# A change to a kernel

A Trainium2 kernel in raw Bass. Each change is traced through the code before it is run; then its result is given, and at the end why.

## The inputs

From the reference program:

~~~python
D_MODEL = 1024
BATCH = 1
SEQ = 1024
DEPTH = 1
D_MIX = D_MODEL
A_HEADS = 8
A_HEAD_DIM = 64
D_A = A_HEADS * A_HEAD_DIM
B_GROUPS = 8
B_GROUP_DIM = 64
D_B = B_GROUPS * B_GROUP_DIM
D_IN = 2 * D_A + D_B
CHUNK = 128
N_EXPERTS = 64
TOP_K = 8
N_EXPERT_GROUPS = 8
TOPK_GROUPS = 4
D_EXPERT = 256
D_SHARED = 256
ROUTED_SCALE = 2.5
EXPERT_BLOCK = 128
EPS = 1e-6
kernel_name = "hybrid_sgu_fnet_moe_encoder"
_drawn_inputs = setup_inputs
def setup_inputs(seed: int = 0) -> dict:
    key = jax.random.key(seed)
    ks = jax.random.split(key, 22)
    f32 = jnp.float32
    L = DEPTH
    def nrm(k, shape, scale):
        return jax.random.normal(k, shape, f32) * scale
    return {
        "x": jax.random.normal(ks[0], (BATCH, SEQ, D_MODEL), f32),
        "norm1_g": 1.0 + nrm(ks[1], (L, D_MODEL), 0.01),
        "w_in": nrm(ks[2], (L, D_MODEL, D_IN), D_MODEL ** -0.5),
        "sgu_ln_g": 1.0 + nrm(ks[3], (L, D_A), 0.01),
        "sgu_ln_b": nrm(ks[4], (L, D_A), 0.02),
        "w_spatial": nrm(ks[5], (L, A_HEADS, CHUNK, CHUNK), CHUNK ** -0.5),
        "b_spatial": 1.0 + nrm(ks[6], (L, A_HEADS, CHUNK), 0.01),
        "out_norm_a_g": 1.0 + nrm(ks[7], (L, D_A), 0.01),
        "out_norm_b_g": 1.0 + nrm(ks[8], (L, D_B), 0.01),
        "w_out": nrm(ks[9], (L, D_MIX, D_MODEL), D_MIX ** -0.5),
        "norm2_g": 1.0 + nrm(ks[10], (L, D_MODEL), 0.01),
        "w_router": nrm(ks[11], (L, D_MODEL, N_EXPERTS), D_MODEL ** -0.5),
        "router_bias": nrm(ks[12], (L, N_EXPERTS), 0.01),
        "w_gate": nrm(ks[13], (L, N_EXPERTS, D_MODEL, D_EXPERT), D_MODEL ** -0.5),
        "w_up": nrm(ks[14], (L, N_EXPERTS, D_MODEL, D_EXPERT), D_MODEL ** -0.5),
        "w_down": nrm(ks[15], (L, N_EXPERTS, D_EXPERT, D_MODEL), D_EXPERT ** -0.5),
        "ws_gate": nrm(ks[16], (L, D_MODEL, D_SHARED), D_MODEL ** -0.5),
        "ws_up": nrm(ks[17], (L, D_MODEL, D_SHARED), D_MODEL ** -0.5),
        "ws_down": nrm(ks[18], (L, D_SHARED, D_MODEL), D_SHARED ** -0.5),
        "final_norm_g": 1.0 + nrm(ks[19], (D_MODEL,), 0.01),
    }
def setup_inputs(seed=0):
    import zlib
    import numpy as np
    out = dict(_drawn_inputs(seed))
    spreads = {}
    factors = {}
    for name, (base, spread) in spreads.items():
        noise = np.random.default_rng([zlib.crc32(name.encode()), seed]).standard_normal(out[name].shape)
        drawn = base * np.exp(spread * noise) if base else spread * noise
        out[name] = __import__('jax').numpy.asarray(drawn.astype(out[name].dtype))
    for name, factor in factors.items():
        out[name] = (out[name] * factor).astype(out[name].dtype)
    return out
~~~

## The kernel

This version passes the check below. Parts that the changes do not touch are left out, as marked.

~~~python
from contextlib import ExitStack
import concourse.bass as bass
from concourse import mybir
P = 128
D = 1024
S = 1024
NC = S // P
KD = D // P
DA = 512
NH = 8
HD = DA // NH
NE = 64
TOPK = 8
NG = 8
GE = NE // NG
TOPG = 4
F = 256
KF = F // P
# ... lines 19 to 21 left out
NITEM = (S * TOPK) // P + NE
TAB = NITEM + 8
GATED = D + NE
ROWS = S + P
FAR = 2048
BIG = 3.0e38
TURN = 3
GU_PARTS = 4
ALU = mybir.AluOpType
ACT = mybir.ActivationFunctionType
AX = mybir.AxisListType
F32 = mybir.dt.float32
BF16 = mybir.dt.bfloat16
F16 = mybir.dt.float16
F32R = mybir.dt.float32r
I32 = mybir.dt.int32
U32 = mybir.dt.uint32
R8 = 0.5 ** 0.5
def build(nc, x, g1, w_in, ln_g, ln_b, wsT, bsT, ga, gb, w_out, g2, w_router, rbias, wg, wu, wd,
          sg, su, sd, dft_pos, dft_ch, gf, out, hn_d, y_d):
    ctx = ExitStack()
    with ctx:
        top = [nc.sbuf_base]
        def place(name, shape, dt, at=None):
            size = 2 if dt in (BF16, F16) else 4
            n = size
            for s in shape[1:]:
                n *= s
            n = (n + 31) // 32 * 32
            if at is None:
                at = top[0]
                top[0] += n
            return nc.alloc_sbuf_tensor_at(name, shape, dt, offset=at)
        base0 = top[0] = (top[0] + 63) // 64 * 64
        KB = 1024
        X_AT = base0
        T_AT = X_AT + 32 * KB
        W_AT = T_AT + 32 * KB
        U_AT = W_AT + 48 * KB
        V_AT = U_AT + 16 * KB
        Z_AT = V_AT + 16 * KB
        S_AT = Z_AT + 16 * KB
        D_AT = S_AT + 8 * KB
        R_AT = D_AT + 8 * KB
        top[0] = R_AT + 12 * KB
        xh = place("xh", [P, NC, D], F32, X_AT)
        T = place("T", [P, KD, S], F32, T_AT)
# ... lines 69 to 79 left out
        U = place("U", [P, 8, 4, P], F32, W_AT + 32 * KB)
# ... lines 81 to 86 left out
        rows = place("rows", [P, 2, D], F32, S_AT)
        dt = place("dt", [P, 2, 4, P], F32, S_AT)
        V = place("V", [P, 2, 4, 2, P], F32, S_AT)
        hsT = place("hsT", [P, KF, S], F32, S_AT)
# ... lines 91 to 93 left out
        lng_row = place("lng_row", [P, DA], F32, R_AT + 4 * KB)
        lnb_row = place("lnb_row", [P, DA], F32, R_AT + 6 * KB)
# ... lines 96 to 104 stand in the diff
        raw_dn = place("raw_dn", [P, 2, KF, D], F32, Z_AT)
# ... lines 106 to 113 stand in the diff
        xTl = place("xTl", [P, KD, P], F32R, R_AT + 4 * KB)
        g2_row = place("g2_row", [P, D], F32)
        idx_all = place("idx_all", [P, TAB], I32, top[0] - 4 * KB)
        row_all = place("row_all", [P, TAB], I32, top[0] - 3 * KB)
        le = place("le", [P, 4, NE], F32, top[0] - 2 * KB)
        dch = place("dch", [P, 3, 2, P], F32)
        C_AT = top[0] - 3 * KB
        scores = place("scores", [P, NC, NE], F32, C_AT)
        mask = place("mask", [P, NC, NE], BF16, C_AT + 2 * KB)
        hs = place("hs", [P, F], F32, C_AT)
        hh = place("hh", [P, F], F32, C_AT + KB)
# ... lines 125 to 140 stand in the diff
        wr_sb = place("wr_sb", [P, KD, NE], F32)
        hTl = place("hTl", [P, KF, P], F32R, top[0] - 2 * KB)
        rb_row = place("rb_row", [P, NE], F32)
# ... lines 144 to 147 left out
        rs = place("rs", [P, 5, NC], F32)
# ... lines 149 to 151 left out
        gidxf = place("gidxf", [P, NC, TOPG], F32)
        gi = place("gi", [P, NG], F32)
        gm = place("gm", [P, NC, NG], F32)
# ... lines 155 to 158 left out
        nch = place("nch", [NE, 1 + MAXCH], F32)
# ... lines 160 to 174 stand in the diff
        def sem(name):
            return ctx.enter_context(nc.semaphore(name))
        s_x = [sem(f"x_in{c}") for c in range(NC)]
        s_wi = [sem(f"w_in_uv_in{k}") for k in range(KD)]
        s_g1, s_wib, s_small, s_dft = sem("g1_in"), sem("w_in_b_in"), sem("small_in"), sem("dft_in")
        s_wo_in, s_sh_in, s_sd_in, s_gf = sem("w_out_in"), sem("shared_in"), sem("shared_down_in"), sem("gf_in")
        s_lr, s_eps = sem("v_rstd"), sem("eps_added")
        s_cst, s_mk, s_info = sem("consts_ready"), sem("const_made"), sem("table_rows")
        s_sq, s_r1, s_xs, s_t1, s_t1a, s_t1d = (sem(n) for n in (
# ... lines 184 to 192 left out
        s_wo, s_hx, s_sq2, s_r2, s_hn, s_t3, s_t3a, s_t3d, s_rt, s_sc = (sem(n) for n in (
            "w_out_done", "h_ready", "sq2", "rstd2", "hn_rows", "hn_tr", "hn_evac_act", "hn_evac_dve", "router_done",
# ... lines 195 to 202 stand in the diff
        s_sc_col = sem("scatter_column")
        s_pick, s_table, s_idx, s_gt, s_gi = (sem(n) for n in (
            "pick_ready", "table_chunk_done", "index_tables", "gate_kept", "gather_column"))
        s_ga = [sem(f"rows_gathered{u}") for u in range(TURN)]
        s_tr, s_xa, s_xd, s_gu, s_si, s_h, s_ht, s_he = (sem(n) for n in (
            "x_tr", "xT_act", "xT_dve", "gate_up", "silu", "h_rows", "h_tr", "hT_ready"))
        s_dn, s_oa, s_turn = sem("down_done"), sem("out_act"), sem("pool_turn")
        s_add = [sem(f"rows_added{u}") for u in range(TURN)]
        s_gu_in = [sem(f"gate_up_in{i}") for i in range(2)]
        s_dn_in = [sem(f"down_in{i}") for i in range(2)]
# ... lines 213 to 219 stand in the diff
        hn_v = hn_d.rearrange("(c p) d -> c p d", p=P)
# ... lines 221 to 227 stand in the diff
            eng.dma_start(raw_gu[:, at, 1, :, :], wu[e].rearrange("(p k) f -> p k f", k=KD)).then_inc(s_gu_in[at], 16)
# ... lines 229 to 233 left out
        def turns(eng):
            return eng.value_load(ends[0:1, 0:1], min_val=NE // TURN, max_val=(NITEM + 1) // TURN)
        def last_turn(eng):
            return eng.value_load(ends[0:1, 1:2], min_val=NE // TURN - 1, max_val=(NITEM + 1) // TURN - 1)
        def last_item(eng):
            return eng.value_load(ends[0:1, 2:3], min_val=NE - 1, max_val=NITEM)
# ... lines 240 to 245 left out
        def _(sp):
# ... lines 247 to 256 left out
            for dst, src in ((lng_row[:, :], spread(ln_g, DA)), (lnb_row[:, :], spread(ln_b, DA)),
# ... lines 258 to 261 left out
                sp.dma_start(dst, src).then_inc(s_small, 16)
            sp.dma_start(w_in_sb[:, :, 2 * DA:], w_in_v[:, :, 2 * DA:]).then_inc(s_wib, 16)
# ... lines 264 to 270 stand in the diff
# ... lines 271 to 290 left out
            def load_next_gu(e, at):
                sp.wait_ge(s_hg, (e - 1) * GU_PARTS)
                sp.sem_inc(s_turn_sp, 1)
                sp.wait_ge(s_lg, (e - 1) * GU_PARTS)
                sp.sem_inc(s_turn_sp, 1)
                load_gu(sp, e, at)
# ... lines 297 to 302 left out
            def gu_landed(at, fills):
                sp.wait_ge(s_gu_in[at], fills * 32)
                sp.sem_inc(s_rg, 1)
# ... lines 306 to 318 stand in the diff
# ... lines 319 to 329 left out
# ... lines 330 to 347 stand in the diff
            def turn_rows(src, banks, count=KD):
                for k in range(count):
                    last = pe.transpose(ps[banks[k // 4]][:, (k % 4) * P:(k % 4 + 1) * P], src[:, k:D:KD], ident[:, :])
# ... lines 351 to 501 left out
            def s_gate_up(q, j):
                th, ft = q // 2, q % 2
                if q >= 2 and j == 0:
                    pe.wait_ge(s_hm, q - 1)
                for k in range(KD):
                    mm = pe.matmul(ps[2 * (q % 2) + j][:, :], sgu_w[:, j, k, ft * P:(ft + 1) * P],
                                   T[:, k, th * 512:(th + 1) * 512], start=(k == 0), stop=(k == KD - 1))
                if j == 1:
                    mm.then_inc(s_q, 1)
# ... lines 511 to 529 stand in the diff
                mm = pe.matmul(ps[4][:, d * NE:], ones[:, :], flat[:, 0:(NC - d) * NE], start=False, stop=True,
                               skip_group_check=True)
# ... lines 532 to 553 stand in the diff
            def gate_up(i, e, at):
                pe.wait_ge(s_hg, (e + 1) * GU_PARTS)
                pe.wait_ge(s_lg, (e + 1) * GU_PARTS)
                pe.wait_ge(s_xd, 2 * i + 2)
                for k in range(KD):
                    for x_, part in ((xTh, 0), (xTh, 1), (xTl, 0)):
                        mm = pe.matmul(ps[3][:, :], x_[:, k, :], w_gu[:, bass.ds(at, 1), part, :, k, :],
# ... lines 561 to 583 left out
            def item(i, u, turn, now, before):
                turn_item((u + 1) % TURN, turn + 1 if u + 1 < TURN else turn + 2)
                if before:
                    down(i - 1, *before, first=isinstance(i, int) and i == 1)
                after_this = expert(i + 1)
                turn_h(i)
                gate_up(i + 1, *after_this)
                return after_this
            def turn_of_items(turn, before):
                now = expert(turn * TURN)
# ... lines 594 to 603 stand in the diff
# ... lines 604 to 606 left out
            pe.wait_ge(s_y0, NC)
            turn_of_items(0, None)
            last = last_item(pe)
# ... lines 610 to 613 left out
        def _(act):
            def square(src, scale, norm, c, done):
                act.activation(junk[:, 0:src.shape[-1]], src, ACT.Square, scale=scale,
                               accum_out=ms[:, norm, c:c + 1]).then_inc(done, 1)
# ... lines 618 to 727 left out
            def split_dn(at):
                for k in range(KF):
                    act.activation(w_dn[:, bass.ds(at, 1), 0, k, :], raw_dn[:, bass.ds(at, 1), k, :],
                                   ACT.Copy).then_inc(s_hd, 1)
# ... lines 732 to 752 left out
            def item(i, u, turn, coming):
                ahead = expert(i + 2)
                silu(i)
                evac_xT(i + 1)
                with act.If(ahead[0] > 0):
                    act.wait_ge(s_rg, ahead[1] + 1)
                    split_gu(ahead[2], (0, 1))
                evac_h(i)
                if not (isinstance(i, int) and i == 0):
                    evac_out(i - 1, (u - 1) % TURN, turn if u else turn - 1)
                with act.If(ahead[0] > 0):
                    split_gu(ahead[2], (2, 3))
                with act.If(coming[0] > 0):
                    act.wait_ge(s_rd, coming[1] + 1)
                    split_dn(coming[2])
                return ahead
            def turn_of_items(turn):
                coming = expert(turn * TURN + 1)
                for u in range(TURN):
# ... lines 772 to 785 stand in the diff
            turn_of_items(0)
            last, turn = last_item(act), last_turn(act)
            with act.Fori(1, turns(act)) as t:
# ... lines 789 to 797 stand in the diff
# ... lines 798 to 872 left out
            for s0 in range(NC + 1):
# ... lines 874 to 879 left out
                if s0 >= 1:
# ... lines 881 to 886 left out
                    dv.tensor_tensor(w_out_rest[:, k, :], w_out_sb[:, k, :], w_out_high[k // 4][:, k % 4, :].bitcast(F32),
                                     ALU.subtract).then_inc(s_wol, 1)
            def rest_cat(c):
                dv.wait_ge(s_ch, c + 1)
                if c >= 2:
# ... lines 892 to 919 stand in the diff
                ins.then_inc(s_rv, 1)
                dv.wait_ge(s_rv, count[0])
            def many(instructions):
                for ins in instructions:
                    count[0] += 1
                    ins.then_inc(s_rv, 1)
                dv.wait_ge(s_rv, count[0])
            def shared_h(q):
                dv.wait_ge(s_ssi, q + 1)
                dv.tensor_tensor(hsT[:, q % 2, (q // 2) * 512:(q // 2 + 1) * 512], s_tmp[:, q % 2, :],
                                 ps[2 * (q % 2) + 1][:, :], ALU.mult).then_inc(s_hm, 1)
            def rest_gu(at, e, parts):
                for m in parts:
                    dv.wait_ge(s_hg, e * GU_PARTS + m + 1)
                    dv.tensor_tensor(gu_part(w_gu[:, :, 1, :, :, :], at, m), gu_part(raw_gu, at, m),
                                     gu_part(w_gu[:, :, 0, :, :, :], at, m).bitcast(F32), ALU.subtract).then_inc(s_lg, 1)
            def rest_dn(at, e):
                for k in range(KF):
# ... lines 938 to 962 stand in the diff
            step(dv.reciprocal(grec[:, :], gsum[:, :]))
            step(dv.tensor_scalar(grec[:, :], grec[:, :], RSCALE, None, ALU.mult))
            step(dv.tensor_tensor(rt_a[:, :, :], rt_a[:, :, :], grec[:, :, None].to_broadcast(wide), ALU.mult))
            dv.sem_inc(s_gates, 1)
# ... lines 967 to 986 left out
            step(dv.tensor_tensor(cols[:, 7:8], cols[:, 0:1], cols[:, 0:1], ALU.add))
            step(dv.tensor_tensor(cols[:, 1:2], cols[:, 7:8], cols[:, 6:7], ALU.add))
            dv.sem_inc(s_cols, 1)
            step(dv.tensor_scalar(ends[0:1, 0:1], ps[6][0:1, NE - 1:NE], 1.0, 1.0 / TURN, ALU.add, ALU.mult))
            many((dv.tensor_scalar(ends[0:1, 1:2], ends[0:1, 0:1], 1.0, None, ALU.subtract),
                  dv.tensor_scalar(ends[0:1, 2:3], ends[0:1, 0:1], float(TURN), 1.0, ALU.mult, ALU.subtract)))
            many((dv.memset(le[:, 3, 0:1], 0.0),
                  dv.tensor_scalar(le[:, 3, 1:NE], le[:, 2, 0:NE - 1], float(P), None, ALU.mult)))
            step(dv.scalar_tensor_tensor(out=rt_b[:, :, :], in0=ps[4][:, :].rearrange("p (c e) -> p c e", c=NC),
                                         scalar=1.0, in1=le[:, 3:4, :].to_broadcast(wide), op0=ALU.add, op1=ALU.add))
            step(dv.tensor_tensor(rt_b[:, :, :], rt_b[:, :, :], mask[:, :, :], ALU.mult))
            many(dv.max(slot8[:, c, :], rt_b[:, c, :]) for c in range(NC))
            step(dv.tensor_scalar(item_i[:, :, :], slot8[:, :, :], 1.0 / P, 0.5 + 0.5 / P, ALU.mult, ALU.subtract))
# ... lines 1000 to 1028 stand in the diff
                after(dv, s_ht, i)
                dv.scalar_tensor_tensor(out=hh[:, :], in0=hs[:, :], scalar=gate[:, u:u + 1],
                                        in1=ps[3][:, F:2 * F], op0=ALU.mult, op1=ALU.mult).then_inc(s_h, 1)
# ... lines 1032 to 1045 left out
            def item(i, u, coming):
                ahead = expert(i + 2)
                gated_h(i, u)
                rest_xT(i + 1)
                with dv.If(ahead[0] > 0):
                    rest_gu(ahead[2], ahead[1], (0, 1))
                rest_h(i)
                with dv.If(ahead[0] > 0):
                    rest_gu(ahead[2], ahead[1], (2, 3))
                with dv.If(coming[0] > 0):
                    rest_dn(coming[2], coming[1])
                return ahead
            def turn_of_items(turn):
                coming = expert(turn * TURN + 1)
                for u in range(TURN):
# ... lines 1061 to 1069 stand in the diff
            for c in range(NC):
                y0(c)
                if c < GU_PARTS:
                    rest_gu(1, 0, (c,))
# ... lines 1074 to 1079 stand in the diff
            with dv.Fori(1, turns(dv)) as t:
# ... lines 1081 to 1095 stand in the diff
            made = [0]
            def make(ins):
                made[0] += 1
                ins.then_inc(s_mk, 1)
# ... lines 1100 to 1125 left out
            def rstd(norm, c, squares, done):
                gp.wait_ge(squares, c + 1)
# ... lines 1128 to 1139 stand in the diff
                gp.wait_ge(s_ln, 3 * (c + 1))
                gp.tensor_tensor(v_sb[:, c, :], v_sb[:, c, :], lng_row[:, :], ALU.mult).then_inc(s_vp, 1)
                gp.wait_ge(s_vp, 2 * c + 1)
                gp.tensor_tensor(v_sb[:, c, :], v_sb[:, c, :], lnb_row[:, :], ALU.add).then_inc(s_vp, 1)
# ... lines 1144 to 1154 left out
# ... lines 1155 to 1161 stand in the diff
                gp.sem_inc(s_turn, 1)
# ... lines 1163 to 1165 left out
            def keep_gate(i, u):
                e = look(gp, 0, i, NE - 1)
                gp.wait_ge(s_tr, i + 1)
                after(gp, s_h, i - 2)
# ... lines 1170 to 1183 stand in the diff
                gp.sem_inc(s_turn, 1)
# ... lines 1185 to 1215 stand in the diff
# ... lines 1216 to 1232 left out
def kernel(**inputs):
# ... lines 1234 to 1243 left out
    order.insert(len(_INS), "final_norm_g")
# ... lines 1245 to 1251 stand in the diff
          h["final_norm_g"], out, hn_d, y_d)
    r = run(nc, [{"in_" + k: np.ascontiguousarray(a[k]) for k in order}], core_ids=[0])
    return r.results[0]["result"].reshape(1, S, D)
~~~

## The check

Each version is built for the chip and then run in the instruction-level simulator with its race detector on. The run must end, and the outputs must be finite and agree with the reference within bounds. A version can fail by a data race, a semaphore race, a deadlock, NaN or inf, wrong values, a read of memory that it has not written, or a refusal by the build. The simulator fills memory that was never written with NaN and refuses most reads of bytes that still belong to an earlier tile.

## Change 1, to the kernel above

~~~diff
--- before.py
+++ after.py
@@ -96,9 +96,9 @@
         ga_row = place("ga_row", [P, DA], F32, R_AT + 8 * KB)
         gb_row = place("gb_row", [P, DA], F32, R_AT + 10 * KB)
         pick = place("pick", [P, 2, TOPK, P], F16, R_AT)
-        hit = place("hit", [P, TOPK, TAB], F16, R_AT + 4 * KB)
+        rt_a = place("rt_a", [P, NC, NE], F32, R_AT + 4 * KB)
         mark = place("mark", [P, 2, TOPK, TAB], F16, R_AT + 6 * KB + 256)
-        count_row = place("count_row", [P, TAB], F32, R_AT + 10 * KB + 768)
+        count_row = place("count_row", [P, TAB], F16, R_AT + 10 * KB + 768)
         copy_row = place("copy_row", [P, TAB], F32, R_AT + 11 * KB + 320)
         token = place("token", [P, NC], F32, R_AT + 11 * KB + 896)
         raw_gu = place("raw_gu", [P, 2, 2, KD, F], F32, U_AT)
@@ -106,8 +106,6 @@
         w_gu = place("w_gu", [P, 2, 2, 2, KD, F], F32R, X_AT)
         w_dn = place("w_dn", [P, 2, 2, KF, D], F32R, W_AT)
         s_tmp = place("s_tmp", [P, 2, 512], F32, W_AT + 24 * KB)
-        rt_a = place("rt_a", [P, NC, NE], F32, W_AT + 28 * KB)
-        rt_b = place("rt_b", [P, NC, NE], F32, W_AT + 30 * KB)
         Xg = place("Xg", [P, TURN, GATED], F32, W_AT + 32 * KB)
         xTh = place("xTh", [P, KD, P], F32R, R_AT)
         ob = place("ob", [P, TURN, D], F32, S_AT)
@@ -125,16 +123,18 @@
         hTh = place("hTh", [P, KF, P], F32R, C_AT + 2 * KB)
         wsp = place("wsp", [P, NH, P], F32)
         M_AT = top[0] - 4 * KB
+        rt_b = place("rt_b", [P, NC, NE], F32, M_AT + KB)
         slot8 = place("slot8", [P, NC, TOPK], F32, M_AT)
         item_i = place("item_i", [P, NC, TOPK], I32, M_AT + 256)
         item8 = place("item8", [P, NC, TOPK], F32, M_AT + 512)
         place8 = place("place8", [P, NC, TOPK], F32, M_AT + 768)
-        m8 = place("m8", [P, NC, NG, 8], F32, M_AT)
-        geq = place("geq", [P, NC, NG, TOPG], F32, M_AT + 2 * KB)
-        gs = place("gs", [P, NC, NG], F32, M_AT + 3 * KB)
-        gtop = place("gtop", [P, NC, 8], F32, M_AT + 3 * KB + 256)
-        gidx = place("gidx", [P, NC, 8], U32, M_AT + 3 * KB + 512)
-        etop = place("etop", [P, NC, 8], F32, M_AT + 3 * KB + 768)
+        m8 = place("m8", [P, 2, NG, 8], F32, M_AT)
+        geq = place("geq", [P, 2, NG, TOPG], F32, M_AT + 512)
+        gs = place("gs", [P, NC, NG], F32, M_AT + 768)
+        gtop = place("gtop", [P, NC, 8], F32, M_AT + 3 * KB)
+        gidx = place("gidx", [P, NC, 8], U32, M_AT + 3 * KB + 256)
+        late_row = place("late_row", [P, TAB], F32, M_AT + 3 * KB)
+        etop = place("etop", [P, NC, 8], F32, M_AT + 3 * KB + 512)
         junk = place("junk", [P, D], BF16)
         bsp = place("bsp", [P, NH], F32)
         ident = place("ident", [P, P], F32)
@@ -160,15 +160,18 @@
         nchb = place("nchb", [NE, P], BF16)
         cols = place("cols", [P, 12], F32)
         tab = place("tab", [2, TAB], I32)
-        ends = place("ends", [1, 4], I32)
+        ends = place("ends", [P, 4], I32)
+        late = place("late", [P, 1], F32)
         mhalf = place("mhalf", [P, 1], F32)
         gate = place("gate", [P, TURN], F32)
         zero = place("zero", [P, P], F32)
         idxg = place("idxg", [P, TURN], I32)
         idxs = place("idxs", [P, TURN], I32)
         assert top[0] <= nc.sbuf_usable_end, (top[0], nc.sbuf_usable_end)
-        gf_row = place("gf_row", [P, D], F32, Z_AT)
-        yb_in = place("yb_in", [P, NC, D], F32, T_AT)
+        gf_row = place("gf_row", [P, D], F32, R_AT + 8 * KB)
+        ya_in = place("ya_in", [P, NC, D], F32, U_AT)
+        yb_in = [place("yb_in0", [P, NC // 2, D], F32, Z_AT), place("yb_in1", [P, NC // 2, D], F32, T_AT)]
+        yc_in = place("yc_in", [P, NC, D], F32, X_AT)
         ps = [ctx.enter_context(nc.psum_tensor(f"ps{i}", [P, 512], F32)) for i in range(6)]
         ps_out = ctx.enter_context(nc.psum_tensor("ps_out", [P, 1024], F32))
         ps += [ps_out[:, 0:512], ps_out[:, 512:1024]]
@@ -195,8 +198,9 @@
             "scores_ready"))
         s_woh, s_wol, s_ch, s_cl = (sem(n) for n in ("w_out_high", "w_out_rest", "cat_high", "cat_rest"))
         s_hst = [sem(f"hn_stored{i}") for i in range(2)]
-        s_q, s_ssi, s_hm, s_sdn, s_y0, s_yst = (sem(n) for n in (
-            "shared_gu", "shared_silu", "shared_h", "shared_down", "y0_ready", "y0_stored"))
+        s_q, s_ssi, s_hm, s_sdn, s_y0, s_dz = (sem(n) for n in (
+            "shared_gu", "shared_silu", "shared_h", "shared_down", "y0_ready", "dump_zeroed"))
+        s_yst = [sem("y0_stored_low"), sem("y0_stored_high")]
         s_mask, s_chunks, s_cols = sem("mask_ready"), sem("chunks_ready"), sem("item_cols_ready")
         s_rv, s_pm, s_tab = sem("routing_step"), sem("routing_matmul"), sem("tables_ready")
         s_gates, s_gst, s_zst = sem("gates_ready"), sem("gates_stored"), sem("second_copy_zeroed")
@@ -213,7 +217,7 @@
         s_rg, s_rd, s_turn_sp = sem("gate_up_landed"), sem("down_landed"), sem("sp_turn")
         s_hg, s_lg, s_hd, s_ld, s_hl = (sem(n) for n in ("gu_high", "gu_rest", "down_high", "down_rest", "hT_rest"))
         s_yl = [sem(f"y_in{c}") for c in range(NC)]
-        s_both = sem("copies_summed")
+        s_both, s_sum = sem("copies_summed"), sem("last_copy_summed")
         s_sqf, s_rf, s_of, s_ost = sem("sqf"), sem("rstdf"), sem("out_rows"), sem("out_stored")
         x_v = x.rearrange("(c p) d -> c p d", p=P)
         out_v = out.rearrange("(c p) d -> c p d", p=P)
@@ -221,7 +225,9 @@
         gates_v = hn_d.rearrange("(c p) d -> p c d", p=P)
         yv = y_d[0:ROWS, :].rearrange("(c p) d -> c p d", p=P)
         yv2 = y_d[ROWS:2 * ROWS, :].rearrange("(c p) d -> c p d", p=P)
-        y2_flat = y_d[ROWS:2 * ROWS, :].rearrange("(p r) (a f) -> p (r a) f", p=P, f=P)
+        yv3 = y_d[2 * ROWS:3 * ROWS, :].rearrange("(c p) d -> c p d", p=P)
+        y23_flat = y_d[ROWS:3 * ROWS, :].rearrange("(p r) (a f) -> p (r a) f", p=P, f=P)
+        dump_flat = y_d[S:ROWS, :].rearrange("p (a f) -> p a f", f=P)
         spread = lambda ap, n: ap.rearrange("(a n) -> a n", a=1).to_broadcast([P, n])
         def load_gu(eng, e, at):
             eng.dma_start(raw_gu[:, at, 0, :, :], wg[e].rearrange("(p k) f -> p k f", k=KD)).then_inc(s_gu_in[at], 16)
@@ -264,7 +270,8 @@
             for c in range(3, NC):
                 next_x(c)
             sp.wait_ge(s_cst, 1)
-            sp.dma_start(y2_flat, zero[:, None, :].to_broadcast([P, (ROWS // P) * KD, P])).then_inc(s_zst, 16)
+            sp.dma_start(dump_flat, zero[:, None, :].to_broadcast([P, KD, P])).then_inc(s_dz, 16)
+            sp.dma_start(y23_flat, zero[:, None, :].to_broadcast([P, 2 * (ROWS // P) * KD, P])).then_inc(s_zst, 16)
             sp.wait_ge(s_za, 2 * NC)
             for c in range(NC):
                 sp.dma_start(xh[:, c, :], x_v[c]).then_inc(s_x[c], 16)
@@ -306,13 +313,18 @@
             def dn_landed(at, fills):
                 sp.wait_ge(s_dn_in[at], fills * 16)
                 sp.sem_inc(s_rd, 1)
-            load_next_gu(2, 1)
             gu_landed(0, 1)
             dn_landed(1, 1)
-            for c in range(NC):
+            def store_y0(c):
                 sp.wait_ge(s_y0, c + 1)
-                sp.dma_start(yv[c], xh[:, c, :]).then_inc(s_yst, 16)
-            sp.dma_start(yv[NC], xh[:, 0, :]).then_inc(s_yst, 16)
+                sp.dma_start(yv[c], xh[:, c, :]).then_inc(s_yst[c // 4], 16)
+            store_y0(0)
+            store_y0(1)
+            load_next_gu(2, 1)
+            for c in range(2, NC):
+                store_y0(c)
+            sp.wait_ge(s_idx, 2)
+            sp.dma_start(gf_row[:, :], spread(gf, D)).then_inc(s_gf, 16)
             with sp.Fori(1, NE // 2 - 1) as t:
                 load_next_gu(t * 2 + 1, 0)
                 gu_landed(1, t + 1)
@@ -330,18 +342,36 @@
             load_next_dn(NE - 1, 0)
             dn_landed(1, NE // 2)
             dn_landed(0, NE // 2)
+            sp.wait_ge(s_hg, NE * GU_PARTS)
+            sp.sem_inc(s_turn_sp, 1)
+            sp.wait_ge(s_lg, NE * GU_PARTS)
+            sp.sem_inc(s_turn_sp, 1)
+            sp.wait_ge(s_hd, NE * KF)
+            sp.sem_inc(s_turn_sp, 1)
+            sp.wait_ge(s_ld, NE * KF)
+            sp.sem_inc(s_turn_sp, 1)
+            before_last = last_turn(sp)
+            for u in range(TURN):
+                sp.wait_ge(s_add[u], before_last * 16)
+                sp.sem_inc(s_turn_sp, 1)
+            for c in range(NC):
+                sp.dma_start(ya_in[:, c, :], yv[c]).then_inc(s_yl[c], 16)
+                if c < NC // 2:
+                    sp.dma_start(yb_in[0][:, c, :], yv2[c]).then_inc(s_yl[c], 16)
+            last = last_item(sp)
+            sp.wait_ge(s_gu, last + 1)
+            sp.sem_inc(s_turn_sp, 1)
+            for c in range(NC // 2, NC):
+                sp.dma_start(yb_in[1][:, c - NC // 2, :], yv2[c]).then_inc(s_yl[c], 16)
             n = turns(sp)
             for u in range(TURN):
                 sp.wait_ge(s_add[u], n * 16)
                 sp.sem_inc(s_turn_sp, 1)
             for c in range(NC):
-                sp.dma_start(xh[:, c, :], yv[c]).then_inc(s_yl[c], 16)
-                sp.dma_start(yb_in[:, c, :], yv2[c]).then_inc(s_yl[c], 16)
-                if c == 0:
-                    sp.dma_start(gf_row[:, :], spread(gf, D)).then_inc(s_gf, 16)
+                sp.dma_start(yc_in[:, c, :], yv3[c]).then_inc(s_yl[c], 16)
             for c in range(NC):
                 sp.wait_ge(s_of, c + 1)
-                sp.dma_start(out_v[c], xh[:, c, :]).then_inc(s_ost, 16)
+                sp.dma_start(out_v[c], ya_in[:, c, :]).then_inc(s_ost, 16)
             sp.wait_ge(s_ost, 16 * NC)
         @block.tensor
         def _(pe):
@@ -511,19 +541,24 @@
             def s_down(c):
                 if c >= 2:
                     pe.wait_ge(s_y0, c - 1)
-                for half in range(2):
+                for half, bank in enumerate(((0, 4), (6, 7))[c % 2]):
                     for k in range(KF):
-                        mm = pe.matmul(ps[4 + 2 * (c % 2) + half][:, :], hsT[:, k, c * P:(c + 1) * P],
+                        mm = pe.matmul(ps[bank][:, :], hsT[:, k, c * P:(c + 1) * P],
                                        sd_w[:, k, half * 512:(half + 1) * 512], start=(k == 0), stop=(k == KF - 1))
                 mm.then_inc(s_sdn, 1)
+            def table(c):
+                pe.wait_ge(s_pick, c + 1)
+                for k in range(TOPK):
+                    mm = pe.matmul(ps[5][:, 0:TAB], pick[:, c % 2, k, :], mark[:, c % 2, k, :],
+                                   start=(c == 0 and k == 0), stop=(c == NC - 1 and k == TOPK - 1))
+                mm.then_inc(s_table, 1)
             pe.wait_ge(s_sh_in, 32)
             pe.wait_ge(s_hx, 2 * NC)
+            pe.wait_ge(s_t3a, NC)
+            pe.wait_ge(s_t3d, NC)
             s_gate_up(0, 0)
-            s_gate_up(0, 1)
             pe.wait_ge(s_mask, 1)
             pe.wait_ge(s_sc, NC)
-            pe.wait_ge(s_t3a, NC)
-            pe.wait_ge(s_t3d, NC)
             flat = mask[:, :, :].rearrange("p c e -> p (c e)")
             pe.matmul(ps[4][:, :], tri[:, :], flat, start=True, stop=True)
             for d in range(1, NC):
@@ -532,22 +567,25 @@
             for c in range(NC):
                 mm = pe.matmul(ps[5][0:NE, 0:1], mask[:, c, :], ones[:, 0:1], start=(c == 0), stop=(c == NC - 1))
             mm.then_inc(s_pm, 1)
-            s_gate_up(1, 0)
+            s_gate_up(0, 1)
             pe.wait_ge(s_chunks, 1)
             pe.matmul(ps[6][:, 0:NE], nchb[:, :], triI[:, :], start=True, stop=True).then_inc(s_pm, 1)
+            s_gate_up(1, 0)
+            pe.wait_ge(s_cols, 1)
+            pe.matmul(ps[7][0:2, 0:P], cols[:, 0:2], ident[:, :], start=True, stop=True).then_inc(s_pm, 1)
             s_gate_up(1, 1)
             s_gate_up(2, 0)
-            pe.wait_ge(s_cols, 1)
-            pe.matmul(ps[7][0:2, 0:P], cols[:, 0:2], ident[:, :], start=True, stop=True).then_inc(s_pm, 1)
+            table(0)
+            table(1)
             s_gate_up(2, 1)
+            table(2)
+            table(3)
             s_gate_up(3, 0)
+            table(4)
+            table(5)
             s_gate_up(3, 1)
-            for c in range(NC):
-                pe.wait_ge(s_pick, c + 1)
-                for k in range(TOPK):
-                    mm = pe.matmul(ps[5][:, 0:TAB], pick[:, c % 2, k, :], mark[:, c % 2, k, :],
-                                   start=(c == 0 and k == 0), stop=(c == NC - 1 and k == TOPK - 1))
-                mm.then_inc(s_table, 1)
+            table(6)
+            table(7)
             def turn_item(u, fills):
                 pe.wait_ge(s_ga[u], 16 * fills)
                 turn_rows(Xg[:, u, :], (1, 2)).then_inc(s_tr, 1)
@@ -594,10 +632,9 @@
                 for u in range(TURN):
                     now, before = item(turn * TURN + u, u, turn, now, before), now
                 return before
-            pe.wait_ge(s_hm, 4)
             pe.wait_ge(s_sd_in, 16)
             pe.wait_ge(s_tab, 1)
-            pe.wait_ge(s_idx, 2)
+            pe.wait_ge(s_hm, 4)
             for c in range(4):
                 s_down(c)
             turn_item(0, 1)
@@ -772,14 +809,12 @@
                     coming = item(turn * TURN + u, u, turn, coming)
             act.wait_ge(s_rg, 1)
             split_gu(1, range(GU_PARTS))
+            act.wait_ge(s_rd, 1)
+            split_dn(1)
             act.wait_ge(s_tab, 1)
             second = expert(1)
             evac_xT(0)
-            act.wait_ge(s_hm, 4)
-            act.wait_ge(s_gst, 16)
-            act.wait_ge(s_rd, 1)
-            split_dn(1)
-            act.wait_ge(s_yst, 16 * (NC + 1))
+            act.wait_ge(s_yst[0], 16 * 4)
             with act.If(second[0] > 0):
                 act.wait_ge(s_rg, second[1] + 1)
                 split_gu(second[2], range(GU_PARTS))
@@ -789,9 +824,9 @@
                 turn_of_items(t)
             evac_out(last, TURN - 1, turn)
             for c in range(NC):
-                act.wait_ge(s_both, c + 1)
+                act.wait_ge(s_sum, c + 1)
                 act.wait_ge(s_sq2, NC) if c == 0 else act.wait_ge(s_sqf, c)
-                square(xh[:, c, :], D ** -0.5, 4, c, s_sqf)
+                square(ya_in[:, c, :], D ** -0.5, 4, c, s_sqf)
         @block.vector
         def _(dv):
             def norm_x(c):
@@ -892,28 +927,6 @@
                     dv.wait_ge(s_wo, c - 1)
                 dv.tensor_tensor(cat_rest[:, c % 2, :, :], T[:, :, c * P:(c + 1) * P],
                                  cat_high[:, c % 2, :, :].bitcast(F32), ALU.subtract).then_inc(s_cl, 1)
-            rest_cat(0)
-            rest_cat(1)
-            for c in range(NC + 1):
-                if c < NC:
-                    dv.wait_ge(s_wo, c + 1)
-                    dv.wait_ge(s_x[c], 32)
-                    for half in range(2):
-                        piece = xh[:, c, half * 512:(half + 1) * 512]
-                        dv.tensor_tensor(piece, ps[2 * (c % 2) + half][:, :], piece, ALU.add).then_inc(s_hx, 1)
-                    if c + 2 < NC:
-                        rest_cat(c + 2)
-                if c >= 1:
-                    dv.wait_ge(s_t3, c)
-                    dv.tensor_copy(T[:, 4:8, (c - 1) * P:c * P], ps[5][:, :].rearrange(
-                        "p (k t) -> p k t", k=4)).then_inc(s_t3d, 1)
-                if c < NC:
-                    dv.wait_ge(s_r2, c + 1)
-                    if c >= 2:
-                        dv.wait_ge(s_t3, c - 1)
-                        dv.wait_ge(s_hst[c % 2], 16 * (c // 2))
-                    dv.scalar_tensor_tensor(out=rows[:, c % 2, :], in0=xh[:, c, :], scalar=rs[:, 3, c:c + 1],
-                                            in1=g2_row[:, :], op0=ALU.mult, op1=ALU.mult).then_inc(s_hn, 1)
             count = [0]
             def step(ins):
                 count[0] += 1
@@ -938,25 +951,52 @@
                     dv.wait_ge(s_hd, e * KF + k + 1)
                     dv.tensor_tensor(w_dn[:, bass.ds(at, 1), 1, k, :], raw_dn[:, bass.ds(at, 1), k, :],
                                      w_dn[:, bass.ds(at, 1), 0, k, :].bitcast(F32), ALU.subtract).then_inc(s_ld, 1)
+            wide = [P, NC, NE]
+            def route(c):
+                dv.wait_ge(s_sc, c + 1)
+                r = c % 2
+                step(dv.tensor_tensor(rt_a[:, c, :], scores[:, c, :], rb_row[:, :], ALU.add))
+                many(dv.max(m8[:, r, g, :], rt_a[:, c, g * GE:(g + 1) * GE]) for g in range(NG))
+                step(dv.tensor_tensor(gs[:, c, :], m8[:, r, :, 0], m8[:, r, :, 1], ALU.add))
+                step(dv.max(gtop[:, c, :], gs[:, c, :]))
+                step(dv.max_index(gidx[:, c, :], gtop[:, c, :], gs[:, c, :]))
+                step(dv.tensor_copy(gidxf[:, c, :], gidx[:, c, 0:TOPG]))
+                step(dv.tensor_tensor(geq[:, r, :, :], gidxf[:, c:c + 1, :].to_broadcast([P, NG, TOPG]),
+                                      gi[:, :, None].to_broadcast([P, NG, TOPG]), ALU.is_equal))
+                step(dv.tensor_reduce(gm[:, c, :], geq[:, r, :, :], AX.X, ALU.max))
+                step(dv.tensor_scalar(gs[:, c, :], gm[:, c, :], 1.0, BIG, ALU.subtract, ALU.mult))
+                by_group = lambda t: t[:, c, :].rearrange("p (g e) -> p g e", g=NG)
+                step(dv.tensor_tensor(by_group(rt_b), by_group(rt_a), gs[:, c, :, None].to_broadcast([P, NG, GE]),
+                                      ALU.add))
+                step(dv.max(etop[:, c, :], rt_b[:, c, :]))
+                step(dv.match_replace(rt_a[:, c, :], etop[:, c, :], rt_b[:, c, :], -3.3e38))
+                step(dv.tensor_tensor(mask[:, c, :], rt_a[:, c, :], rt_b[:, c, :], ALU.not_equal))
             dv.wait_ge(s_cst, 1)
-            dv.wait_ge(s_sc, NC)
-            wide = [P, NC, NE]
-            step(dv.tensor_tensor(rt_a[:, :, :], scores[:, :, :], rb_row[:, None, :].to_broadcast(wide), ALU.add))
-            many(dv.max(m8[:, c, g, :], rt_a[:, c, g * GE:(g + 1) * GE]) for c in range(NC) for g in range(NG))
-            step(dv.tensor_tensor(gs[:, :, :], m8[:, :, :, 0], m8[:, :, :, 1], ALU.add))
-            many(dv.max(gtop[:, c, :], gs[:, c, :]) for c in range(NC))
-            many(dv.max_index(gidx[:, c, :], gtop[:, c, :], gs[:, c, :]) for c in range(NC))
-            step(dv.tensor_copy(gidxf[:, :, :], gidx[:, :, 0:TOPG]))
-            step(dv.tensor_tensor(geq[:, :, :, :], gidxf[:, :, None, :].to_broadcast([P, NC, NG, TOPG]),
-                                  gi[:, None, :, None].to_broadcast([P, NC, NG, TOPG]), ALU.is_equal))
-            step(dv.tensor_reduce(gm[:, :, :], geq[:, :, :, :], AX.X, ALU.max))
-            step(dv.tensor_scalar(gs[:, :, :], gm[:, :, :], 1.0, BIG, ALU.subtract, ALU.mult))
-            by_group = lambda t: t[:, :, :].rearrange("p c (g e) -> p c g e", g=NG)
-            step(dv.tensor_tensor(by_group(rt_b), by_group(rt_a), gs[:, :, :, None].to_broadcast([P, NC, NG, GE]),
-                                  ALU.add))
-            many(dv.max(etop[:, c, :], rt_b[:, c, :]) for c in range(NC))
-            many(dv.match_replace(rt_a[:, c, :], etop[:, c, :], rt_b[:, c, :], -3.3e38) for c in range(NC))
-            step(dv.tensor_tensor(mask[:, :, :], rt_a[:, :, :], rt_b[:, :, :], ALU.not_equal))
+            rest_cat(0)
+            rest_cat(1)
+            for c in range(NC + 1):
+                if c < NC:
+                    dv.wait_ge(s_wo, c + 1)
+                    dv.wait_ge(s_x[c], 32)
+                    for half in range(2):
+                        piece = xh[:, c, half * 512:(half + 1) * 512]
+                        dv.tensor_tensor(piece, ps[2 * (c % 2) + half][:, :], piece, ALU.add).then_inc(s_hx, 1)
+                    if c + 2 < NC:
+                        rest_cat(c + 2)
+                if c >= 1:
+                    dv.wait_ge(s_t3, c)
+                    dv.tensor_copy(T[:, 4:8, (c - 1) * P:c * P], ps[5][:, :].rearrange(
+                        "p (k t) -> p k t", k=4)).then_inc(s_t3d, 1)
+                if c < NC:
+                    dv.wait_ge(s_r2, c + 1)
+                    if c >= 2:
+                        dv.wait_ge(s_t3, c - 1)
+                        dv.wait_ge(s_hst[c % 2], 16 * (c // 2))
+                    dv.scalar_tensor_tensor(out=rows[:, c % 2, :], in0=xh[:, c, :], scalar=rs[:, 3, c:c + 1],
+                                            in1=g2_row[:, :], op0=ALU.mult, op1=ALU.mult).then_inc(s_hn, 1)
+                if 2 <= c:
+                    route(c - 2)
+            route(NC - 1)
             dv.sem_inc(s_mask, 1)
             step(dv.tensor_tensor(rt_a[:, :, :], scores[:, :, :], mask[:, :, :], ALU.mult))
             step(dv.tensor_reduce(gsum[:, :], rt_a[:, :, :], AX.X, ALU.add))
@@ -1000,29 +1040,35 @@
             step(dv.tensor_copy(item8[:, :, :], item_i[:, :, :]))
             step(dv.scalar_tensor_tensor(out=place8[:, :, :], in0=item8[:, :, :], scalar=-float(P), in1=slot8[:, :, :],
                                          op0=ALU.mult, op1=ALU.add))
+            many((dv.tensor_scalar(ends[:, 3:4], le[:, 2, NE - 1:NE], 1.0, 1.0 / TURN, ALU.add, ALU.mult),))
+            step(dv.tensor_copy(late[:, :], ends[:, 3:4]))
+            step(dv.tensor_scalar(late[:, :], late[:, :], 1.0, float(TURN), ALU.subtract, ALU.mult))
             dv.wait_ge(s_pm, 3)
             dv.tensor_copy(tab[0:2, 0:P], ps[7][0:2, 0:P]).then_inc(s_tab, 1)
-            shared_h(1)
             dv.wait_ge(s_info, 3)
             def slot_marks(c):
                 if c >= 2:
                     dv.wait_ge(s_table, c - 1)
-                step(dv.tensor_tensor(hit[:, :, :], count_row[:, None, :].to_broadcast([P, TOPK, TAB]),
-                                      item8[:, c, :, None].to_broadcast([P, TOPK, TAB]), ALU.is_equal))
-                dv.tensor_scalar(mark[:, c % 2, :, :], hit[:, :, :], token[:, c:c + 1], None, ALU.mult).then_inc(s_rv, 1)
-                count[0] += 1
-                step(dv.tensor_tensor(pick[:, c % 2, :, :], count_row[:, None, 1:P + 1].to_broadcast([P, TOPK, P]),
-                                      place8[:, c, :, None].to_broadcast([P, TOPK, P]), ALU.is_equal))
+                marks = [dv.tensor_scalar(mark[:, c % 2, k, :], count_row[:, :], item8[:, c, k:k + 1], token[:, c:c + 1],
+                                          ALU.is_equal, ALU.mult) for k in range(TOPK)]
+                picks = [dv.tensor_scalar(pick[:, c % 2, k, :], count_row[:, 1:P + 1], place8[:, c, k:k + 1], None,
+                                          ALU.is_equal) for k in range(TOPK)]
+                many(marks + picks)
                 dv.sem_inc(s_pick, 1)
-            for c in range(NC):
+            slot_marks(0)
+            slot_marks(1)
+            shared_h(1)
+            for c in range(2, NC):
                 slot_marks(c)
-                if c == 3:
+                if c == 5:
                     shared_h(2)
-            shared_h(3)
+            step(dv.tensor_scalar(late_row[:, :], count_row[:, :], late[:, 0:1], 2.0 * ROWS, ALU.is_ge, ALU.mult))
+            step(dv.tensor_tensor(copy_row[:, :], copy_row[:, :], late_row[:, :], ALU.max))
             dv.wait_ge(s_table, NC)
             dv.tensor_scalar(idx_all[:, :], ps[5][:, 0:TAB], float(FAR), dump[:, 0:1], ALU.add, ALU.min).then_inc(s_idx, 1)
             dv.wait_ge(s_idx, 1)
             dv.tensor_tensor(row_all[:, :], idx_all[:, :], copy_row[:, :], ALU.add).then_inc(s_idx, 1)
+            shared_h(3)
             def gated_h(i, u):
                 dv.wait_ge(s_si, i + 1)
                 dv.wait_ge(s_gt, i + 1)
@@ -1061,9 +1107,9 @@
                     coming = item(turn * TURN + u, u, coming)
             def y0(c):
                 dv.wait_ge(s_sdn, c + 1)
-                for half in range(2):
+                for half, bank in enumerate(((0, 4), (6, 7))[c % 2]):
                     piece = xh[:, c, half * 512:(half + 1) * 512]
-                    ins = dv.tensor_tensor(piece, ps[4 + 2 * (c % 2) + half][:, :], piece, ALU.add)
+                    ins = dv.tensor_tensor(piece, ps[bank][:, :], piece, ALU.add)
                 ins.then_inc(s_y0, 1)
             dv.wait_ge(s_tab, 1)
             second = expert(1)
@@ -1074,6 +1120,8 @@
                 if c == 5:
                     rest_xT(0)
             rest_dn(1, 0)
+            dv.wait_ge(s_yst[0], 16 * 4)
+            dv.wait_ge(s_yst[1], 16 * 4)
             with dv.If(second[0] > 0):
                 rest_gu(second[2], second[1], range(GU_PARTS))
             turn_of_items(0)
@@ -1081,15 +1129,21 @@
                 turn_of_items(t)
             def both_copies(c):
                 dv.wait_ge(s_yl[c], 32)
-                dv.tensor_tensor(xh[:, c, :], xh[:, c, :], yb_in[:, c, :], ALU.add).then_inc(s_both, 1)
-            both_copies(0)
-            both_copies(1)
+                dv.tensor_tensor(ya_in[:, c, :], ya_in[:, c, :], yb_in[c // 4][:, c % 4, :], ALU.add).then_inc(s_both, 1)
+            def last_copy(c):
+                dv.wait_ge(s_both, c + 1)
+                dv.wait_ge(s_yl[c], 48)
+                dv.tensor_tensor(ya_in[:, c, :], ya_in[:, c, :], yc_in[:, c, :], ALU.add).then_inc(s_sum, 1)
+            for c in range(NC):
+                both_copies(c)
+            last_copy(0)
+            last_copy(1)
             dv.wait_ge(s_gf, 16)
             for c in range(NC):
                 if c + 2 < NC:
-                    both_copies(c + 2)
+                    last_copy(c + 2)
                 dv.wait_ge(s_rf, c + 1)
-                dv.scalar_tensor_tensor(out=xh[:, c, :], in0=xh[:, c, :], scalar=rs[:, 4, c:c + 1],
+                dv.scalar_tensor_tensor(out=ya_in[:, c, :], in0=ya_in[:, c, :], scalar=rs[:, 4, c:c + 1],
                                         in1=gf_row[:, :], op0=ALU.mult, op1=ALU.mult).then_inc(s_of, 1)
         @block.gpsimd
         def _(gp):
@@ -1128,12 +1182,13 @@
                 inverse_root(rs[:, norm, c:c + 1], ms[:, norm, c:c + 1], done)
             rstd(0, 0, s_sq, s_r1)
             rstd(0, 1, s_sq, s_r1)
-            gp.wait_ge(s_small, 16 * 9)
             for step_ in range(NC + 1):
                 if step_ + 2 < NC:
                     rstd(0, step_ + 2, s_sq, s_r1)
                 if step_ == 0:
                     continue
+                if step_ == 1:
+                    gp.wait_ge(s_small, 16 * 9)
                 c = step_ - 1
                 gp.wait_ge(s_ln, 3 * c + 2)
                 inverse_root(vr[:, c:c + 1], bag[:, c, 1:2], s_lr)
@@ -1155,7 +1210,7 @@
             for c in range(NC):
                 rstd(3, c, s_sq2, s_r2)
             top_row = gp.to_reg(S - 1)
-            top_dump = gp.to_reg(2 * ROWS - 1)
+            top_dump = gp.to_reg(3 * ROWS - 1)
             def gather(i, u):
                 gp.tensor_copy(idxg[:, u:u + 1], idx_all[:, bass.ds(i, 1)]).then_inc(s_gi, 1)
                 gp.wait_ge(s_gi, i + 1)
@@ -1170,14 +1225,16 @@
                 gp.sem_inc(s_turn, 1)
                 gp.tensor_copy(gate[:, u:u + 1], Xg[:, u, bass.ds(e + D, 1)]).then_inc(s_gt, 1)
                 gp.wait_ge(s_gt, i + 1)
-            def add_rows(i, u, turn):
+            def add_rows(i, u, turn, same_copy=False):
                 after(gp, s_add[u], 16 * turn)
                 gp.sem_inc(s_turn, 1)
                 gp.tensor_copy(idxs[:, u:u + 1], row_all[:, bass.ds(i, 1)]).then_inc(s_sc_col, 1)
                 gp.wait_ge(s_sc_col, i + 1)
                 gp.sem_inc(s_turn, 1)
                 gp.wait_ge(s_oa, i + 1)
-                if u < 2:
+                if same_copy and u > 0:
+                    gp.wait_ge(s_add[u - 1], 16 * turn + 16)
+                elif u < 2:
                     after(gp, s_add[u + 1], 16 * turn)
                 else:
                     gp.wait_ge(s_add[0], 16 * turn + 16)
@@ -1185,31 +1242,34 @@
                 gp.indirect_dma_start(out=y_d[:, :], out_offset=bass.IndirectOffsetOnAxis(ap=idxs[:, u:u + 1], axis=0),
                                       in_=ob[:, u, :], in_offset=None, compute_op=ALU.add,
                                       bounds_check=top_dump).then_inc(s_add[u], 16)
-            def item(i, u, turn):
+            def item(i, u, turn, same_copy=False):
                 keep_gate(i + 1, (u + 1) % TURN)
                 gather(i + 1 + TURN, (u + 1) % TURN)
                 if not (isinstance(i, int) and i == 0):
-                    add_rows(i - 1, (u - 1) % TURN, turn if u else turn - 1)
-            def turn_of_items(turn):
+                    add_rows(i - 1, (u - 1) % TURN, turn if u else turn - 1, same_copy and u > 0)
+            def turn_of_items(turn, same_copy=False):
                 for u in range(TURN):
-                    item(turn * TURN + u, u, turn)
+                    item(turn * TURN + u, u, turn, same_copy)
             gp.wait_ge(s_hst[0], 16 * 4)
             gp.wait_ge(s_hst[1], 16 * 4)
             gp.wait_ge(s_gst, 16)
             gp.wait_ge(s_tab, 1)
             gp.wait_ge(s_q, 4)
             gp.wait_ge(s_idx, 2)
+            gp.wait_ge(s_dz, 16)
             for i in range(TURN):
                 gather(i, i)
             keep_gate(0, 0)
             gather(TURN, 0)
             gp.wait_ge(s_zst, 16)
-            gp.wait_ge(s_yst, 16 * (NC + 1))
+            gp.wait_ge(s_yst[0], 16 * 4)
+            gp.wait_ge(s_yst[1], 16 * 4)
             turn_of_items(0)
             last, turn = last_item(gp), last_turn(gp)
-            with gp.Fori(1, turns(gp)) as t:
+            with gp.Fori(1, last_turn(gp)) as t:
                 turn_of_items(t)
-            add_rows(last, TURN - 1, turn)
+            turn_of_items(turn, same_copy=True)
+            add_rows(last, TURN - 1, turn, same_copy=True)
             for c in range(NC):
                 rstd(4, c, s_sqf, s_rf)
 BUTTERFLY = 24
@@ -1245,7 +1305,7 @@
     h = {k: nc.dram_tensor("in_" + k, a[k].shape, F32, kind="ExternalInput").ap() for k in order}
     out = nc.dram_tensor("result", (S, D), F32, kind="ExternalOutput").ap()
     hn_d = nc.dram_tensor("hn_rows_dram", (S, GATED), F32, kind="Internal").ap()
-    y_d = nc.dram_tensor("y_rows_dram", (2 * ROWS, D), F32, kind="Internal").ap()
+    y_d = nc.dram_tensor("y_rows_dram", (3 * ROWS, D), F32, kind="Internal").ap()
     build(nc, h["x"], h["norm1_g"], h["w_in"], h["sgu_ln_g"], h["sgu_ln_b"], h["w_spatial"], h["b_spatial"],
           h["out_norm_a_g"], h["out_norm_b_g"], h["w_out"], h["norm2_g"], h["w_router"], h["router_bias"],
           h["w_gate"], h["w_up"], h["w_down"], h["ws_gate"], h["ws_up"], h["ws_down"], h["dft_pos"], h["dft_ch"],
~~~

### Trace

1. The diff, in order.
   - rt_a moves to R_AT+4K and rt_b to M_AT+1K. `hit` goes, count_row becomes F16, and m8 and geq become two-deep. late_row, late and a taller `ends` are added.
   - gf_row moves to R_AT+8K, ya_in to U_AT, yb_in to Z_AT and T_AT, and yc_in to X_AT.
   - s_yst is split in two; s_dz and s_sum are added. y_d grows to 3·ROWS, with a wider zeroing DMA and a dump zeroing DMA.
   - SP: the y0 stores are reordered, gf is loaded early, and the final loads come in three groups on `s_yl[c]`.
   - PE: s_down banks become (0,4)/(6,7); `table(c)` is interleaved with s_gate_up.
   - ACT: split_dn(1) is earlier, waits are removed, and the final square reads ya_in.
   - DVE: routing per chunk, marks by tensor_scalar, late rows, a three-way final sum.
   - GpSimd: the s_small wait moves, and the last turn is peeled with same_copy.

2. Do the routing placements collide? rt_a is 2 KiB at R_AT+4K..6K; mark starts at 6K+256 and takes 2·8·136·2 = 4352 bytes, ending at 10K+256, before count_row at 10K+768. In M_AT, m8 is 0..512, geq 512..768, gs 768..1024, rt_b 1K..3K, gtop, gidx and etop 3K..3K+768. late_row (544 bytes) lies over gtop, gidx and part of etop, all dead after routing. xTl covers rt_a, but rest_xT(0) needs the rows gathered for item 0, and GpSimd does `gp.wait_ge(s_gst, 16)` before gathering. That closes it.

3. Per-chunk routing. route(0) runs at c = 2, after `s_hn` of chunk 2, and waits `s_sc` ≥ 1. T chunk 0 was evacuated by DVE at c = 1. At c = 8, route(6) runs, then route(7). The ACT and PE loops that make the scores are left out; the printed DVE order gives every DVE input for chunk c−2 before its wait. Each dependent DVE operation is a `step` or `many`, which waits on s_rv, so same-engine read-after-write is covered.

4. Can the interleaved tables hang? table(0) and table(1) need slot_marks(0) and (1), which wait on no table. shared_h(1) needs s_q = 2, produced by s_gate_up(1,1) earlier on PE. slot_marks(2) and (3) need s_table 1 and 2. s_gate_up(3,0) needs s_hm 2, given by shared_h(1). slot_marks(5) needs s_table 4; shared_h(2) needs s_q 3, issued before table(2). table(6) and (7) follow s_gate_up(3,1). No cycle appears. Bank 5 is used only for tables here, so `start` at c = 0 does not disturb banks 0..3.

5. Are the s_down banks free? PE waits `s_hm` ≥ 4, and DVE's shared_h(3) follows its reads of ps[4], ps[5], ps[6] and ps[7]. Bank 0 was consumed by shared_h(2). Reuse waits `s_y0` ≥ c−1. Banks 1 and 2 for turn_item are free by the same wait.

6. xh against w_gu slot 0. w_gu slot 0 is 32 KiB: high part X_AT..+16K (chunks 0..3), rest part +16K..+32K (chunks 4..7). ACT writes only the high part after s_yst[0] ≥ 64; DVE writes the rest after both halves. split_dn(1) writes W_AT+16K..24K; s_tmp is at 24K and the old rt_a stood at 28K, so neither is touched by ACT. The rest of slot 1 is DVE's, after its own shared_h(3).

7. Mark operands: F16 input with F32 pointer scalars of one dtype and SBUF output are legal. count_row values to 135 and 2.0·ROWS = 2304 in F32 are exact. The line that fills count_row is left out, so its F16 form cannot be checked.

8. The peeled last turn. With n turns, the loop runs 1..n−2 and the peel does n−1. Items ≥ late = (n−1)·3 get row offset 2304, the third copy, up to row 3455 = 3·ROWS−1. In it, u = 1 waits s_add[0] and u = 2 waits s_add[1] for this turn, so the adds to one copy are serialised. y23_flat has 2·9·8 = 144 pieces of 128, matching the broadcast.

9. The buffers for the final loads. ya_in replaces raw_gu (32 KiB) after s_hg and s_lg reach 256; yb_in[0] replaces raw_dn (16 KiB) after s_hd and s_ld reach 128; yb_in[1] over w_gu slot 1 waits `s_gu` ≥ last+1. Copies 0 and 1 are read after every s_add reaches 16·(n−1), when only copy-2 adds remain. gf_row waits s_idx 2, after the last reads of mark and copy_row. The memory is covered.

10. The semaphore of those loads. SP issues `ya_in[:, c, :]` with +16 on s_yl[c], the yb load with +16 on s_yl[c], and then, after the s_add waits, `sp.dma_start(yc_in[:, c, :], yv3[c]).then_inc(s_yl[c], 16)`. DVE waits `dv.wait_ge(s_yl[c], 32)` in both_copies and 48 in last_copy. Does anything hold the third load until the first two have landed, or until DVE has passed its 32? Between the yb and yc loads SP waits only s_add[u] ≥ 16·n (and s_gu for the upper chunks). It never waits on s_yl or s_both.

11. Could s_add order it indirectly? The last adds need s_oa from ACT and earlier adds, none of which needs both_copies; DVE reaches both_copies only after its own item loop. So for c = 4, ya and yb may stand at 16 + 8 while yc has given 8: the value is 32 with half of yb_in[1] still unlanded. The Trainium skill's DMA page states this case: with two DMAs in flight on one semaphore, a later one's early engine completions can fill the count. It also says DMAs on one queue are not completion-ordered, so SP issue order gives nothing. The 48 wait is the full total and is sound; the 32 wait is not. The old code had only two loads and a wait for their whole sum.

12. Weighing. Space, banks, the peeled adds and table order hold on the printed lines. The 32 wait on s_yl[c] can be met by three different DMAs' increments, and this unordered structure is present on every schedule. Its consequence, a stale read of ya_in or yb_in, is only possible. The forecast is that the race detector reports the wait on s_yl as a semaphore race.

Verdict before the run: it fails with a semaphore race (chance of passing: 12 in 100).

### Result

The version failed with a semaphore race.

~~~text
SemaphoreRace: SP (I-438) increments semaphore 230:y_in0 from 32 to 48 and is not ordered after DVE (I-7264)'s wait for it >= 32, which can be met by SP (I-392) (incremented it to 16), SP (I-393) (incremented it to 32) and also by SP (I-393) (incremented it to 32) and this update: on hardware the wait may pass after either.
~~~

## Why change 1 failed

Another version passed the same check. Against the failing version (the hunks that bear on the fault; 5 others are left out):

~~~diff
--- before.py
+++ after.py
@@ -355,14 +355,14 @@
                 sp.wait_ge(s_add[u], before_last * 16)
                 sp.sem_inc(s_turn_sp, 1)
             for c in range(NC):
-                sp.dma_start(ya_in[:, c, :], yv[c]).then_inc(s_yl[c], 16)
+                sp.dma_start(ya_in[:, c, :], yv[c]).then_inc(s_x[c], 16)
                 if c < NC // 2:
-                    sp.dma_start(yb_in[0][:, c, :], yv2[c]).then_inc(s_yl[c], 16)
+                    sp.dma_start(yb_in[0][:, c, :], yv2[c]).then_inc(s_x[c], 16)
             last = last_item(sp)
             sp.wait_ge(s_gu, last + 1)
             sp.sem_inc(s_turn_sp, 1)
             for c in range(NC // 2, NC):
-                sp.dma_start(yb_in[1][:, c - NC // 2, :], yv2[c]).then_inc(s_yl[c], 16)
+                sp.dma_start(yb_in[1][:, c - NC // 2, :], yv2[c]).then_inc(s_x[c], 16)
             n = turns(sp)
             for u in range(TURN):
                 sp.wait_ge(s_add[u], n * 16)
@@ -1128,11 +1129,11 @@
             with dv.Fori(1, turns(dv)) as t:
                 turn_of_items(t)
             def both_copies(c):
-                dv.wait_ge(s_yl[c], 32)
+                dv.wait_ge(s_x[c], 64)
                 dv.tensor_tensor(ya_in[:, c, :], ya_in[:, c, :], yb_in[c // 4][:, c % 4, :], ALU.add).then_inc(s_both, 1)
             def last_copy(c):
                 dv.wait_ge(s_both, c + 1)
-                dv.wait_ge(s_yl[c], 48)
+                dv.wait_ge(s_yl[c], 16)
                 dv.tensor_tensor(ya_in[:, c, :], ya_in[:, c, :], yc_in[:, c, :], ALU.add).then_inc(s_sum, 1)
             for c in range(NC):
                 both_copies(c)
~~~

SP puts three loads of each chunk on one semaphore: `ya_in[:, c, :]` and the `yb_in` load each add 16 to `s_yl[c]`, then `sp.dma_start(yc_in[:, c, :], yv3[c]).then_inc(s_yl[c], 16)` adds a third. DVE's `both_copies(c)` waits for 32. Between the second and third load SP never waits on `s_yl[c]` or `s_both`. The message names chunk 0: I-392 and I-393 raise y_in0 to 32, I-438 raises it to 48, and nothing orders I-438 after DVE's wait I-7264 for 32.

The deciding rule is the message's: an increment beyond those a wait counts on, if it could also help meet that wait, must be ordered after the wait or after the increments that the wait counts on. The Trainium skill's DMA page gives the hardware reason: SDMA engines finish independently, so a later DMA's partial increments can fill a count before an earlier one has landed. The chip could therefore read unlanded bytes; the harm is possible, not certain, and not run.

In the original kernel `s_yl[c]` had only two loads, and 32 was their full sum. The repair moves ya and yb to `s_x[c]`, already at 32 from the x loads, waits for 64, and leaves yc alone on `s_yl[c]` with a wait for 16. Each wait is again the full total, so this cures the fault.

The trace in hindsight. Steps 10 and 11 decided it; the cause matches the message.

Step 2: mark "ending at 10K+256" is false: 6K+256 plus 4352 bytes ends at 10K+512, still below 10K+768.

Step 5: "Bank 0 was consumed by shared_h(2)" is false: `shared_h` reads `ps[2 * (q % 2) + 1]`, bank 1 for q = 2; it waits `s_ssi`, whose producer is left out.

Step 10: "(and s_gu for the upper chunks)" is reversed: the s_gu wait precedes the upper yb loads and lies between yb and yc for the lower chunks.

Step 11: "half of yb_in[1] still unlanded" is too wide: the count 16 + 8 + 8 leaves half of chunk 4's yb load open, and chunk 4 is one of the four chunks in `yb_in[1]`.

Steps 3 and 7 rested on left-out lines. The message settles the s_yl question; it does not itself settle the other closures.

To carry over. When a change adds another DMA on a semaphore that an earlier wait counts at a partial total, check that the new DMA is issued only after that wait has passed or after the DMAs that it counts have landed; issue order on one queue provides neither.
